# A change to a kernel

A Trainium2 kernel in raw Bass. Each change is traced through the code before it is run; then its result is given, and at the end why.

## The inputs

From the reference program:

~~~python
D_MODEL = 1024
BATCH = 1
SEQ = 512
DEPTH = 2
DEC_BATCH = 8
DEC_SEQ = 1
PAST_LEN = 2048
PAGE_SIZE = 128
N_EVEN = (DEPTH + 1) // 2
N_ODD = DEPTH // 2
HG_HEADS = 4
HG_DK = 128
HG_DV = 128
HG_CHUNK = 64
MLA_HEADS = 4
Q_LORA = 384
KV_LORA = 256
NOPE_DIM = 128
ROPE_DIM = 64
V_DIM = 128
ROPE_THETA = 10000.0
MLA_SCALE = (NOPE_DIM + ROPE_DIM) ** -0.5
Q_BLOCK = 128
CONV_DIM = D_MODEL
CONV_WIDTH = 31
PEER_HEADS = 8
N_KEYS = 128
N_EXPERTS = N_KEYS * N_KEYS
PEER_DK = 256
PEER_HALF = PEER_DK // 2
PEER_TOPK = 16
PEER_BLOCK = 256
DN_ALPHA = (2 * DEPTH) ** 0.25
DN_BETA = (8 * DEPTH) ** -0.25
LN_EPS = 1e-5
RMS_EPS = 1e-6
HG_QK_W = HG_HEADS * HG_DK
HG_V_W = HG_HEADS * HG_DV
MIX_IN_SIZES = (HG_QK_W, HG_QK_W, HG_V_W, HG_V_W, Q_LORA, KV_LORA, ROPE_DIM)
MIX_IN = sum(MIX_IN_SIZES)
SPLIT_POINTS = [int(v) for v in np.cumsum(MIX_IN_SIZES)[:-1]]
MIX_OUT = HG_V_W + MLA_HEADS * V_DIM
kernel_name = 'hybrid_hgrn2_mla_conformer_peer_step'
~~~

The reference program's inputs, by name, type and shape:

~~~text
x_prompt: float32 [1, 512, 1024]
x_sample: float32 [8, 1, 1024]
cache_mla_latent: float32 [1, 160, 128, 256]
cache_mla_krope: float32 [1, 160, 128, 64]
state_hgrn: float32 [1, 8, 4, 128, 128]
state_conv: float32 [1, 8, 30, 1024]
page_table: int32 [8, 16]
hg_lb_logits: float32 [3, 512]
mix_w_in: float32 [1, 1024, 2752]
mla_q_norm: float32 [1, 384]
mla_w_uq: float32 [1, 384, 768]
mla_kv_norm: float32 [1, 256]
mla_w_ukv: float32 [1, 256, 4, 256]
hg_out_norm: float32 [1, 128]
mix_w_out: float32 [1, 1024, 1024]
conv_w_pw1: float32 [1, 1024, 2048]
conv_b_pw1: float32 [1, 2048]
conv_w_dw: float32 [1, 31, 1024]
conv_b_dw: float32 [1, 1024]
conv_ln_g: float32 [1, 1024]
conv_ln_b: float32 [1, 1024]
conv_w_pw2: float32 [1, 1024, 1024]
conv_b_pw2: float32 [1, 1024]
peer_w_q: float32 [2, 1024, 2048]
peer_sub_keys: float32 [2, 2, 8, 128, 128]
peer_u: float32 [2, 16384, 1024]
peer_v: float32 [2, 16384, 1024]
ln_g: float32 [2, 2, 1024]
ln_b: float32 [2, 2, 1024]
~~~

## The kernel

This version passes the check below. Parts that the changes do not touch are left out, as marked.

~~~python
from contextlib import ExitStack
import concourse.bass as bass
import numpy as np
from concourse import mybir
F32 = mybir.dt.float32
F32R = mybir.dt.float32r
U32 = mybir.dt.uint32
I32 = mybir.dt.int32
ALU = mybir.AluOpType
ACT = mybir.ActivationFunctionType
AX = mybir.AxisListType
P = 128
D = 1024
KC = D // P
TP, TS = 512, 8
# ... lines 16 to 22 stand in the diff
CL, NCH = 128, 4
QL, KVL, ROPE = 384, 256, 64
QC, CC = QL // P, KVL // P
PAST, PAGE = 2048, 128
# ... lines 27 to 31 left out
NK = 128
# ... lines 33 to 42 left out
GB = 8
NG = NK // GB
QT = 32
TD = 448
# ... lines 47 to 58 stand in the diff
ZERO, FILLS = 1024, 8
RING, LAG = 8, 4
STARTS = tuple(t * TT for t in range(NP)) + (TD,)
SHARES = ((0, SQ // 2), (SQ // 2, SQ), (SQ, (SQ + NQ) // 2), ((SQ + NQ) // 2, NQ))
# ... lines 63 to 65 left out
VEC = {}
# ... lines 67 to 74 left out
def bc(ap, axis, n):
    a = ap.unsqueeze(axis)
    shape = list(a.shape)
    shape[axis] = n
    return a.broadcast_to(shape)
def halves(ap):
    return ap.rearrange("p (a t) -> p a t", a=2)
def wait(eng, sem, value):
    eng.wait_ge(sem, value)
    if not isinstance(value, int):
        eng.nop(nofuse=True)
class Chain:
    def __init__(self, eng, sem):
        self.eng, self.sem, self.n = eng, sem, 0
    def __call__(self, ins, base=0):
        self.n += 1
        ins.then_inc(self.sem, 1)
        wait(self.eng, self.sem, base + self.n)
class Stage:
# ... lines 94 to 96 left out
        self.ctx.__enter__()
        return self
    def __exit__(self, *a):
        if self.sems and a[0] is None:
# ... lines 101 to 109 stand in the diff
        return self.sems[-1]
    def block(self):
        return self.nc.Block()
def load_ahead(sp, loads, fetched):
# ... lines 114 to 123 left out
def load_constants(nc, a, k, arrive):
    with Stage(nc, "load") as s:
        zeroed = s.sem("zeroed")
        filled = s.sem("filled")
        with s.block() as block:
# ... lines 129 to 140 left out
            def _(g):
# ... lines 142 to 145 left out
                g.iota(k.iota[:], pattern=[[1, P]], base=0, channel_multiplier=0,
                       allow_small_or_imprecise_dtypes=True).then_inc(filled, 1)
                g.wait_ge(filled, 2)
class Clearing:
# ... lines 150 to 157 left out
    def part(self, pool, n):
        w = NK * NS * TT // ZERO // FILLS
        pool.dma_start(self.table[:, w * n:w * (n + 1)], bc(self.zero[:], 1, w)).then_inc(self.cleared, 16)
    def end(self, pool):
        pool.wait_ge(self.cleared, 16 * FILLS)
def linear(nc, k, name, w, rhs, out, m, kc, residual=False, bias=None, arrive=None, clear=None, norm=None):
    with Stage(nc, name) as s:
        slab = k.ring
        slab_h = s.sb("slab_h", [P, 2, kc, P], F32R, align=LINE)
        slab_l = s.sb("slab_l", [P, 2, kc, P], F32R, align=LINE)
        rhs_h = s.sb("rhs_h", [P, kc, 2, TW], F32R, align=LINE)
        rhs_l = s.sb("rhs_l", [P, kc, 2, TW], F32R, align=LINE)
# ... lines 170 to 182 left out
        with s.block() as block:
# ... lines 184 to 192 left out
            def _(sp):
                for b in range(2):
                    if norm:
                        sp.dma_start(slab[:, b], w[b]).then_inc(landed[b], 16)
                    else:
                        sp.sem_inc(landed[b], 16)
                with sp.Fori(0, m // 2 - 1) as i:
                    for b in range(2):
                        wait(sp, slab_split, 2 * i + b + 1)
# ... lines 202 to 225 left out
            def _(act):
                def high(i, b):
                    act.wait_ge(landed[b], 16 * i + 16)
                    act.activation(slab_h[:, b], slab[:, b], ACT.Copy).then_inc(slab_high, 1)
# ... lines 230 to 236 left out
                for c in range(0 if norm else kc):
                    if arrive:
                        act.wait_ge(arrive.rows[c], 16)
                    act.activation(rhs_h[:, c, :, 0:TH], halves(rhs[:, c]), ACT.Copy).then_inc(rhs_high, 1)
                if residual:
                    act.activation(out[:], k.x[:], ACT.Copy, scale=ALPHA).then_inc(scaled, 1)
# ... lines 243 to 250 left out
            def _(v):
                def low(i, b):
                    v.wait_ge(slab_high, 2 * i + b + 1)
                    v.tensor_tensor(slab_l[:, b], slab[:, b], slab_h[:, b].bitcast(F32), ALU.subtract
                                    ).then_inc(slab_split, 1)
                def collect(i, b):
# ... lines 257 to 259 left out
                    if bias is not None:
                        at = VEC[bias] + 2 * i + b
                        ins = v.scalar_tensor_tensor(o, banks, k.vec[:, bass.ds(at, 1)], o, ALU.add, ALU.add)
# ... lines 263 to 267 left out
                v.sem_inc(psum_free, 2)
# ... lines 269 to 273 left out
                for c in range(0 if norm else kc):
                    v.wait_ge(rhs_high, c + 1)
                    v.tensor_tensor(rhs_l[:, c, :, 0:TH], halves(rhs[:, c]), rhs_h[:, c, :, 0:TH].bitcast(F32), ALU.subtract).then_inc(rhs_split, 1)
# ... lines 277 to 291 left out
class Norm:
# ... lines 293 to 324 left out
    def centre(self, v):
        v.memset(self.eps[:], LN_EPS).then_inc(self.eps_ready, 1)
        for h in range(2):
            v.wait_ge(self.mean_ready, h + 1)
            for c in range(0, KC, 2):
                rows = self.rows[:, c:c + 2, self.part[h]]
                v.tensor_tensor(rows, rows, bc(self.k.ps[:, h, 0:TH], 1, 2), ALU.subtract).then_inc(self.centred, 1)
    def scale(self, v):
# ... lines 333 to 339 left out
        def times(h, *pairs):
            for c in pairs:
                rows = self.rows[:, c:c + 2, self.part[h]]
                v.tensor_tensor(rows, rows, bc(self.rstd[:, self.part[h]], 1, 2), ALU.mult).then_inc(self.normed, 1)
        def low(h, c):
            if self.low is not None:
                v.wait_ge(self.out_high, KC // 2 * h + c // 2 + 1)
                v.tensor_tensor(self.low[:, c:c + 2, h, 0:TH], self.out[:, c:c + 2, self.part[h]],
                                self.high[:, c:c + 2, h, 0:TH].bitcast(F32), ALU.subtract).then_inc(self.out_split, 1)
# ... lines 349 to 415 left out
class Kept:
    def __init__(self, nc, ctx):
        def sb(name, shape, dt=F32):
            return ctx.enter_context(nc.sbuf_tensor(name, shape, dt))
# ... lines 420 to 424 left out
        self.iota = sb("iota", [P, P])
        self.ring = sb("ring", [P, 2, KC, P])
        self.ps = ctx.enter_context(nc.psum_tensor("ps", [P, 8, 512], F32))
    def col(self, name, j=0):
        at = VEC[name] + j
        return self.vec[:, at:at + 1]
def recurrence(nc, k, a, proj, cat):
    ON_ACT = 5
    with Stage(nc, "rec") as s:
# ... lines 434 to 476 left out
        with s.block() as block:
# ... lines 478 to 497 left out
            def _(act):
# ... lines 499 to 515 left out
                for level in range(ON_ACT, LEVELS):
# ... lines 517 to 519 left out
                    for b in range(0, CL, 2 * m):
                        rows, cols = slice(b, b + m), slice(b + m, b + 2 * m)
# ... lines 522 to 525 left out
                act.activation(kt[:, 2:4].rearrange("s h c d -> s h (c d)"), k.ps[:, 2:4, :], ACT.Copy).then_inc(kt_act, 1)
# ... lines 527 to 530 left out
            def _(v):
# ... lines 532 to 535 left out
                v.tensor_tensor(lb[:, 0:3], logit, bc(lb[:, 3], 1, 3), ALU.subtract).then_inc(lb_m, 1)
# ... lines 537 to 554 left out
                v.tensor_tensor(fs[:], fs[:], bc(lb[:, 4], 2, TS), ALU.add).then_inc(fs_ready, 1)
# ... lines 556 to 604 left out
                for c in range(NCH):
# ... lines 606 to 609 left out
                    else:
                        v.wait_ge(state_ready, c)
                        last = pre[:].rearrange("p h (c t) -> p h c t", t=CL)
# ... lines 613 to 688 left out
def norms(nc, k, proj, cat, ckv, rstd, ahead):
# ... lines 690 to 692 left out
    with Stage(nc, "norms") as s:
# ... lines 694 to 706 left out
        with s.block() as block:
# ... lines 708 to 734 left out
            def _(v):
# ... lines 736 to 747 left out
                v.sem_inc(inverse, 1)
# ... lines 749 to 757 left out
def latent_queries(nc, k, a, proj, wuq, wuk, qn, qabs, qpe, qodd, kpe, ckv, pages, ct, landed):
    with Stage(nc, "lq") as s:
# ... lines 760 to 762 left out
        plain = s.sb("plain", [P, T])
# ... lines 764 to 773 left out
        with s.block() as block:
            @block.sync
            def _(sp):
                for half in range(2):
# ... lines 778 to 780 left out
                    sp.dma_start(plain[p], proj[0:ROPE, 3 * H + QC + CC, :]).then_inc(tables, 16)
# ... lines 782 to 795 left out
            def _(pe):
# ... lines 797 to 806 left out
                for pair in range(H // 2):
                    for sw in range(2):
                        pe.wait_ge(free, n - 1)
                        at = H * P + sw * H * ROPE + pair * P
# ... lines 811 to 859 left out
def attention(nc, k, a, qabs, qpe, qodd, kpe, ckv, proj, pages, ct, landed):
# ... lines 861 to 869 left out
    NS = TS * H
# ... lines 871 to 876 left out
    with Stage(nc, "pa") as s:
# ... lines 878 to 896 left out
        add = s.sb("add", [P, CC, TS, H])
# ... lines 898 to 928 left out
        S, PT, R, SC, TR, O = 0, 1, 2, 3, 5, 7
        with s.block() as block:
# ... lines 931 to 945 left out
            def _(pe):
# ... lines 947 to 984 left out
                def prompt_out(n):
# ... lines 986 to 988 left out
                    for i, (qb, h) in enumerate(items[n]):
                        for c in range(CC):
                            at = i * KVL + c * P
# ... lines 992 to 1012 left out
                for c in range(CC):
                    pe.matmul(k.ps[:, O, 0:NS], k.ones[:], prod[:, c].rearrange("p n h -> p (n h)"),
                              start=(c == 0), stop=False)
                pe.matmul(k.ps[:, O, 0:NS], k.ones[0:ROPE, :], prod[0:ROPE, CC].rearrange("p n h -> p (n h)"),
# ... lines 1017 to 1031 left out
                pe.transpose(k.ps[:, PT, 0:TS], wpad[:].rearrange("n g x -> n (g x)"), k.ident[0:TS, 0:TS])
                pe.matmul(k.ps[:, PT, P:P + NS], k.ones[0:TS, :], dg8[:].rearrange("n m h -> n (m h)"), start=True, stop=True
# ... lines 1034 to 1042 left out
            def _(v):
# ... lines 1044 to 1087 left out
                for c in range(CC):
                    v.tensor_tensor(prod[:, c], qa[:, c, :, 0:H], bc(ckv[:, c, TP:T], 2, H), ALU.mult)
                v.tensor_tensor(prod[0:ROPE, CC], qa[0:ROPE, CC, :, 0:H], bc(kpe[0:ROPE, TP:T], 2, H), ALU.mult).then_inc(prod_ready, 1)
# ... lines 1091 to 1095 left out
                v.tensor_copy(snew[:].rearrange("p n h -> p (n h)"), k.ps[:, O, 0:NS]).then_inc(new_read, 1)
                v.wait_ge(new_read, 1)
                chain(v.tensor_tensor(pick8[:], snew[0:TS].rearrange("m n h -> m h n"), bc(k.ident[0:TS, 0:TS], 1, H), ALU.mult))
# ... lines 1099 to 1117 left out
                v.tensor_tensor(w8[:, 0:NGR], sm, bc(m8[:], 1, NGR), ALU.subtract)
                v.tensor_tensor(w8[:, NGR], new8[:], m8[:], ALU.subtract).then_inc(w_shifted, 1)
# ... lines 1120 to 1124 left out
                v.tensor_tensor(wpad[:, :, 0:H], w8[:, 0:NGR], bc(z8[:], 1, NGR), ALU.mult)
                chain(v.tensor_tensor(m8[:], z8[:], w8[:, NGR], ALU.mult))
                v.tensor_tensor(dg8[:], bc(m8[:], 1, TS), bc(k.ident[0:TS, 0:TS], 2, H), ALU.mult).then_inc(w_ready, 1)
                v.wait_ge(w_turned, 1)
                v.tensor_tensor(wrow[:], bc(k.ps[:, PT, 0:TS], 2, H), bc(sel[:], 1, TS), ALU.mult).then_inc(wrow_ready, 1)
                for c in range(CC):
                    ins = v.tensor_tensor(add[:, c], bc(ckv[:, c, TP:T], 2, H),
                                          k.ps[:, PT, P:P + NS].rearrange("p (n h) -> p n h", n=TS), ALU.mult)
                chain(ins)
                v.wait_ge(merged, 1)
                for c in range(CC):
                    v.tensor_tensor(olat[:, :, c, TP:T].rearrange("p h n -> p n h"), add[:, c],
                                    k.ps[:, SC + c, 0:NS].rearrange("p (n h) -> p n h", n=TS), ALU.add)
            @block.scalar
            def _(act):
# ... lines 1140 to 1149 left out
                for n in range(TS):
# ... lines 1151 to 1158 left out
                    act.activation(spt, k.ps[:, PT, :], ACT.Copy).then_inc(spt_ready, 1)
# ... lines 1160 to 1230 left out
class Overlay:
    def __init__(self, nc, s, name, size):
        self.nc, self.name = nc, f"{s.name}_{name}"
        self.at = (nc.sbuf_base + LINE - 1) // LINE * LINE
        self.end = self.at + size
        s.sb(name, [P, size // 4], align=LINE)
    def row(self):
        return Row(self)
class Row:
    def __init__(self, over):
        self.over, self.at = over, over.at
    def sb(self, name, shape, dt=F32):
        n = 4
        for d in shape[1:]:
            n *= d
        t = self.over.nc.alloc_sbuf_tensor_at(f"{self.over.name}_{name}", shape, dt, offset=self.at)
        self.at += (n + 31) // 32 * 32
        assert self.at <= self.over.end, (name, self.at - self.over.end)
        return t
def peer_layer(nc, k, a, layer):
    with Stage(nc, f"peer{layer}") as s:
        xh = s.sb("xh", [P, KC, 2, TW], F32R, align=LINE)
# ... lines 1253 to 1259 stand in the diff
        crest = s.sb("crest", [TT, PH, NCAND])
        best = s.sb("best", [TT, PH, TOPK])
        expd = s.sb("expd", [TT, PH, TOPK])
        pos = s.sb("pos", [TT, PH, TOPK], U32)
        part = s.sb("part", [TT, PH, TOPK], U32)
        shift = s.sb("shift", [TT, 2, PH, TOPK], U32)
        is_b = s.sb("is_b", [TT, PH, TOPK])
        ra = s.sb("ra", [TT, PH, TOPK])
        rb = s.sb("rb", [TT, PH, TOPK])
        pick = s.sb("pick", [TT, PH * TOPK, TOPK])
# ... lines 1270 to 1275 stand in the diff
        place = s.sb("place", [TT, NS])
        pair_of = s.sb("pair_of", [TT, P])
        v_idx = s.sb("v_idx", [TT, P], U32)
        h_idx = s.sb("h_idx", [TT, P], U32)
# ... lines 1280 to 1282 left out
        over = Overlay(nc, s, "over_s", 4 * D + LINE)
        first = over.row()
        gate_s = first.sb("gate_s", [TT, NS, P])
        at_gate = first.sb("at_gate", [TT, NS, P], U32)
        low_i = first.sb("low_i", [TT, P], U32)
# ... lines 1288 to 1292 left out
        act = s.sb("act", [P, 4, T], align=LINE)
        over = Overlay(nc, s, "over_x", 4 * RING * D)
        first = over.row()
        xl = first.sb("xl", [P, KC, 2, TW], F32R)
        values = first.sb("values", [TT, NT, HP, TOPK])
        ranks = first.sb("ranks", [TT, NT, HP, TOPK])
        rows = over.row().sb("rows", [TT, RING, D])
# ... lines 1300 to 1307 stand in the diff
        al = then.sb("al", [P, 2, TP], F32R)
        over = Overlay(nc, s, "over_b", 33280)
        first = over.row()
        slab_h = first.sb("slab_h", [P, 2, KC, P], F32R)
        slab_l = first.sb("slab_l", [P, 2, KC, P], F32R)
        keys = first.sb("keys", [P, HP, NK])
        q = first.sb("q", [P, 2, NT * TT])
        rest = first.sb("rest", [TT, NT, NK])
        top = first.sb("top", [TT, NT, TOPK])
        topi = first.sb("topi", [TT, NT, TOPK], U32)
        then = over.row()
        g = then.sb("g", [P, 2, NK, QT])
# ... lines 1320 to 1327 left out
        gates_of = (a["gates"].rearrange("g n j i t -> (g n j i t)")[0:NG * NK * GB * (TD - NS * TT)]
# ... lines 1329 to 1332 left out
        iota16 = k.iota[0:TT, 0:TOPK]
# ... lines 1334 to 1354 left out
        turned = s.sem("turned")
        cols_ready = s.sem("cols_ready")
        cols_copied = s.sem("cols_copied")
        one_made = s.sem("one_made")
# ... lines 1359 to 1364 stand in the diff
        scattered = [s.sem(f"scattered{t}") for t in range(NS)]
        idx_made = s.sem("idx_made")
        rows_landed = [s.sem(f"rows_landed{b}") for b in range(RING)]
        picked_landed = [s.sem(f"picked_landed{b}") for b in range(2)]
# ... lines 1369 to 1378 left out
        with s.block() as block:
            @block.sync
            def _(sp):
                def load(n, b):
                    wait(sp, split_done, n - 1)
                    sp.dma_start(u[:, b % 2], a["peer_u"][bass.ds(layer * NK + n, 1)]
                                 .rearrange("o p k e -> (o p) k e")).then_inc(landed[b % 2], 16)
                def load_v(m, b):
                    wait(sp, split_done, NK + m - 1)
                    sp.dma_start(u[:, b % 2].rearrange("p k e -> p (k e)"), a["peer_v"][bass.ds(layer * NK + m, 1)]
                                 .rearrange("o e d -> (o e) d")).then_inc(landed[b % 2], 16)
                def store(n, b):
                    wait(sp, gelu_ready, n + 3)
                    sp.dma_start(a["hidden"][bass.ds(n, 1)].rearrange("o p t -> (o p) t"), act[:, b % 4]
                                 ).then_inc(hid_stored[b % 4], 16)
# ... lines 1394 to 1400 stand in the diff
                def load_gates(grp, par, c):
                    q0, q1 = SHARES[c]
                    if c < 2:
                        src = summed_of[bass.ds(grp, 1), :, q0:q1]
# ... lines 1405 to 1408 left out
                def load_hid(m, b):
                    if isinstance(m, int) and m < 4:
                        sp.wait_ge(hid_stored[b % 4], 16 * (NK // 4) + 16)
                    else:
                        wait(sp, gated_ready, m - 3)
# ... lines 1414 to 1422 left out
                def find(i, b, slabs_left=True):
                    n = 4 * i + b
                    if slabs_left:
                        wait(sp, slab_split, n + 1)
# ... lines 1427 to 1435 left out
                def plain(n, b):
                    load(n + LOAD, b + LOAD)
                    store(n, b)
                with sp.Fori(FIND // 4, ONES // 4) as i:
                    for b in range(4):
                        plain(4 * i + b, b)
                for b in range(4):
# ... lines 1443 to 1453 stand in the diff
                        store_gates(PT * t + pieces - 1, (pieces - 1) % 2, b)
                for t in range(NP - 1 - NS):
                    tile(t, BATCHES)
                tile(NP - 1 - NS, LAST)
                with sp.Fori((TAIL + PLAIN) // 4, READY // 4) as i:
                    for b in range(4):
                        plain(4 * i + b, b)
                for n in range(READY, NK):
# ... lines 1462 to 1466 left out
                    if n == READY:
                        for b in range(2):
                            sp.wait_ge(g_stored[b], 64 * ((NQ - SQ + 1 - b) // 2) + 64)
                        for t in range(NS):
# ... lines 1471 to 1476 left out
                def out(grp, par, b, last=False):
                    m = GB * grp + b
                    if not last or b + LOW < GB:
                        load_hid(m + LOW, b + LOW)
                    if not last or b + LOAD < GB:
                        load_v(m + LOAD, b + LOAD)
                def refill(grp, par, c):
                    wait(sp, gated_ready, GB * (grp + 1))
# ... lines 1485 to 1552 left out
            def _(pe):
                def project(s, b, first=False):
                    pe.wait_ge(slab_split, s + 1)
                    pe.wait_ge(q_copied, s + 1)
                    for h in range(2):
                        for c in range(KC):
                            if first:
# ... lines 1560 to 1581 left out
                def turn_picks(n):
                    pe.wait_ge(ijg_ready, n + 1)
                    for c in range(3):
                        mm = pe.transpose(turn[:, c], ijg[:, c], k.ident[:])
# ... lines 1586 to 1598 stand in the diff
                pe.wait_ge(q_cleared, 1)
                with pe.Fori(0, HP // 4 - 1) as i:
                    for b in range(4):
                        project(4 * i + b + 1, b + 1)
# ... lines 1603 to 1609 left out
                with pe.Fori(FIND // 4, ONES // 4) as i:
                    for b in range(4):
                        hidden(4 * i + b, b)
                def tile(t, batches):
                    first = ONES + PER_TILE * t
                    for b in range(PLAIN - 1):
                        hidden(first + b, b)
                    turn_picks(t + NS + 1)
                    hidden(first + PLAIN - 1, PLAIN - 1)
                    with pe.Fori(0, batches // 4) as v:
                        for b in range(4):
                            gates(BATCHES * t + 4 * v + b, b)
                            hidden(first + PLAIN + 4 * v + b, b)
                for t in range(NP - 1 - NS):
                    tile(t, BATCHES)
                tile(NP - 1 - NS, LAST)
# ... lines 1626 to 1628 left out
                def out(m, b, first=False, last=False):
                    pe.wait_ge(split_done, NK + m + 1)
                    pe.wait_ge(a_ready, m + 1)
                    for c in chunks:
                        if first and c in (0, 2):
                            pe.wait_ge(gelu_ready, NK + 1 + c // 2)
                        o = k.ps[:, c, 0:TD]
                        pe.matmul(o, ul[:, b % 4, c], ah[:, b % 2, 0:TD], start=first, stop=False)
                        pe.matmul(o, uh[:, b % 4, c], al[:, b % 2, 0:TD], start=False, stop=False)
                        mm = pe.matmul(o, uh[:, b % 4, c], ah[:, b % 2, 0:TD], start=False, stop=last)
                        if last:
# ... lines 1640 to 1646 stand in the diff
                    for b in range(4):
                        out(4 * i + b, b)
                for m in range(NK - 4, NK):
                    out(m, m, False, m == NK - 1)
# ... lines 1651 to 1656 left out
            def _(act_e):
                def slab_top(s, b):
                    act_e.wait_ge(slab_landed[b % 2], 8 * (s - b % 2) + 16)
                    if not isinstance(s, int) or s >= 2:
                        act_e.wait_ge(summed, s - 1)
                    act_e.activation(slab_h[:, b % 2], slab[:, b % 2], ACT.Copy).then_inc(slab_high, 1)
                def high(n, b, behind_gelu=False):
                    act_e.wait_ge(landed[b % 2], 8 * (n - b % 2) + 16)
                    if not behind_gelu and (not isinstance(n, int) or n >= 4):
                        act_e.wait_ge(block_done, n - 3)
                    act_e.activation(uh[:, b % 4], u[:, b % 2], ACT.Copy).then_inc(high_done, 1)
                def gelu(n, b):
                    act_e.wait_ge(block_done, n + 1)
                    act_e.wait_ge(hid_stored[b % 4], 4 * (n - b % 4) + 16)
                    act_e.activation(halves(act[:, b % 4]), hidden_of[b % 2], ACT.Gelu).then_inc(gelu_ready, 1)
                def copy_q(s, b):
# ... lines 1673 to 1688 stand in the diff
                    act_e.sem_inc(g_stored[b], 64)
                norm.squares(act_e)
                slab_top(0, 0)
                norm.outputs(act_e)
# ... lines 1693 to 1696 left out
                def find(i, b, last=False):
                    n = 4 * i + b
                    if not last or b + 2 < 4:
                        slab_top(n + 2, b + 2)
                    high(n + LOW, b + LOW, behind_gelu=True)
                    if not last or b + 1 < 4:
                        copy_q(n + 1, b + 1)
                    gelu(n, b)
                with act_e.Fori(0, HP // 4 - 1) as i:
# ... lines 1706 to 1709 left out
                def exponentials(n):
                    act_e.wait_ge(centred, n + 1)
                    act_e.activation(expd[:], expd[:], ACT.Exp).then_inc(exped, 1)
                for n in range(FIND, ONES):
                    high(n + LOW, n + LOW)
                    gelu(n, n)
                    if n % 8 == 4:
                        exponentials((n - FIND) // 8)
                def plain(n, b):
                    high(n + LOW, b + LOW)
                    gelu(n, b)
                def tile(t, last=False):
                    first = ONES + PER_TILE * t
                    for b in range(PLAIN):
# ... lines 1724 to 1732 stand in the diff
                for t in range(NP - 1 - NS):
                    tile(t)
                tile(NP - 1 - NS, True)
                with act_e.Fori(TAIL // 4, NK // 4) as i:
                    for b in range(4):
                        plain(4 * i + b, b)
                for m in range(4):
                    high(NK + m + LOW, m + LOW)
                with act_e.Fori(1, NK // 4 - 1) as i:
# ... lines 1742 to 1745 left out
            def _(v):
                def slab_low(s, b):
                    v.wait_ge(slab_high, s + 1)
                    v.tensor_tensor(slab_l[:, b % 2], slab[:, b % 2], slab_h[:, b % 2].bitcast(F32), ALU.subtract
                                    ).then_inc(slab_split, 1)
                def low(n, b):
                    v.wait_ge(high_done, n + 1)
                    v.tensor_tensor(ul[:, b % 4], u[:, b % 2], uh[:, b % 4].bitcast(F32), ALU.subtract).then_inc(split_done, 1)
                v.memset(q[:, :, T:NT * TT], 0.0).then_inc(q_cleared, 1)
                v.sem_inc(score_free, 1)
# ... lines 1756 to 1761 left out
                def search(i, b, chain, base):
                    s = 4 * i + b
                    sc = score
                    wait(v, score_ready, s + 3)
# ... lines 1766 to 1773 left out
                    wait(v, score_free, s + 2)
# ... lines 1775 to 1783 left out
                def find(i, last=False):
                    chain = Chain(v, link)
                    for b in range(4):
                        if not last or b + 2 < 4:
# ... lines 1788 to 1794 left out
                def select(piece, n, t, chain, base):
# ... lines 1796 to 1799 left out
                    def equal(r):
                        chain(v.tensor_tensor(pick[:], bc(r[:].rearrange("t h r -> t (h r)"), 2, TOPK),
                                              bc(iota16, 1, PH * TOPK), ALU.is_equal), base)
                    def weigh(p):
                        chain(v.tensor_tensor(wide, wide, bc(rank[:, :, p, :], 2, TOPK), ALU.mult), base)
                    if piece == 0:
                        v.tensor_tensor(cand[:, :, 0:CANDA * 16].rearrange("t h (x y) -> t h x y", y=16),
                                        bc(val[:, :, 0, 0:CANDA], 3, 16), bc(val[:, :, 1, :], 2, CANDA), ALU.add)
                        chain(v.tensor_tensor(cand[:, :, CANDA * 16:NCAND].rearrange("t h (x y) -> t h x y", y=4),
                                              bc(val[:, :, 0, CANDA:16], 3, 4), bc(val[:, :, 1, 0:4], 2, CANDB), ALU.add), base)
# ... lines 1810 to 1812 left out
                    elif piece in (1, 2):
                        for h in range(4 * piece - 4, 4 * piece):
# ... lines 1815 to 1817 left out
                    elif piece == 3:
# ... lines 1819 to 1821 left out
                    elif piece == 4:
# ... lines 1823 to 1825 left out
                        v.tensor_tensor(expd[:], best[:], bc(best[:, :, 0], 2, TOPK), ALU.subtract).then_inc(centred, 1)
                    elif piece == 5:
# ... lines 1828 to 1831 left out
                        v.tensor_tensor(ra[:], shift[:, 1], shift[:, 0], ALU.subtract)
                        chain(v.tensor_single_scalar(pos[:], pos[:], 15, ALU.bitwise_and), base)
                        v.tensor_scalar(ra[:], ra[:], -12.0, None, ALU.add)
                        chain(v.tensor_tensor(rb[:], part[:], pos[:], ALU.subtract), base)
                    elif piece == 6:
# ... lines 1837 to 1840 left out
                    elif piece == 7:
                        equal(ra)
                    elif piece == 8:
                        weigh(0)
                    elif piece == 9:
                        chain(v.tensor_reduce(ijg[:, 0], pick[:], AX.X, ALU.add), base)
                    elif piece == 10:
                        equal(rb)
                    elif piece == 11:
                        weigh(1)
                    elif piece == 12:
# ... lines 1852 to 1855 left out
                        v.tensor_tensor(ijg[:, 2].rearrange("t (h r) -> t h r", h=PH), expd[:], bc(total[:], 2, TOPK),
                                        ALU.mult).then_inc(ijg_ready, 1)
                STEPS = 18
                def choose(n, t, first, base):
                    chain = Chain(v, elink)
                    for b in range(8):
                        low(first + b + LOW, b + LOW)
                        for piece in ((0,), (1, 2), (3, 4), (5, 6), (7, 8), (9, 10), (11, 12), ())[b]:
                            select(piece, n, t, chain, base)
                    assert chain.n == STEPS, chain.n
                v.tensor_tensor(number[:], k.ident[:], k.iota[:], ALU.mult).then_inc(idx_made, 1)
# ... lines 1867 to 1873 left out
                v.scalar_tensor_tensor(place[:, 0:1], group[:], float((GB - 1) * QT), token[:], ALU.mult, ALU.add
                                       ).then_inc(idx_made, 1)
                v.wait_ge(idx_made, 5)
                for t in range(1, NS):
# ... lines 1878 to 1880 left out
                for t in range(NS):
                    choose(t, t, FIND + 8 * t, STEPS * t)
                    at, made = at_gate[:, t], 6 + 3 * t
# ... lines 1884 to 1886 left out
                    v.tensor_scalar(pair_of[:], ijg[:, 1], float(SQ * GB * QT), place[:, t:t + 1], ALU.mult, ALU.add
# ... lines 1888 to 1890 left out
                    v.scalar_tensor_tensor(pair_of[:], ijg[:, 0], float(NK * SQ * QT), pair_of[:], ALU.mult, ALU.add
                                           ).then_inc(idx_made, 1)
                    v.wait_ge(idx_made, made + 2)
                    v.scalar_tensor_tensor(pair_of[:], low_i[:], float(QT - NK * SQ * QT), pair_of[:], ALU.mult, ALU.add
                                           ).then_inc(idx_made, 1)
                    v.wait_ge(idx_made, made + 3)
                    v.tensor_copy(at, pair_of[:]).then_inc(at_ready, 1)
                made = 6 + 3 * NS
                v.wait_ge(at_ready, NS)
                choose(NS, NP, FIND + 8 * NS, STEPS * NS)
                v.wait_ge(ijg_ready, NS + 1)
# ... lines 1902 to 1905 left out
                v.tensor_scalar(pair_of[:], pair_of[:], float(T), float(TD), ALU.mult, ALU.add).then_inc(idx_made, 1)
                v.wait_ge(idx_made, made + 2)
                v.tensor_scalar(h_idx[:], pair_of[:], token[:], None, ALU.add).then_inc(idx_ready, 1)
                v.wait_ge(idx_ready, 1)
# ... lines 1910 to 1921 stand in the diff
                    first = ONES + PER_TILE * t
                    for b in range(PLAIN + LAST if last else PER_TILE):
                        if b < PLAIN:
                            low(first + b + LOW, b + LOW)
# ... lines 1926 to 1937 stand in the diff
                for t in range(NP - 1 - NS):
                    tile(t)
                tile(NP - 1 - NS, True)
                def product(m, b, par):
# ... lines 1942 to 1946 left out
                    if not isinstance(m, int) or m:
                        wait(v, a_ready, m)
# ... lines 1949 to 1951 left out
                def split(m, b):
                    v.wait_ge(block_done, NK + m - 1)
                    wait(v, gated_ready, m + 1)
                    v.tensor_copy(ah[:, b % 2, 0:TD], gated[:, 0:TD]).then_inc(a_high, 1)
                    wait(v, a_high, m + 1)
                    v.tensor_tensor(al[:, b % 2, 0:TD], gated[:, 0:TD], ah[:, b % 2, 0:TD].bitcast(F32), ALU.subtract
                                    ).then_inc(a_ready, 1)
                def add_pick(n, b):
                    if b % 8 == 0:
# ... lines 1961 to 1963 left out
                        wait(v, weight_made, n + 8)
# ... lines 1965 to 1972 left out
                    else:
                        wait(v, pick_done, n)
# ... lines 1975 to 2004 left out
def pointwise_conv(nc, k, a, y):
# ... lines 2006 to 2009 left out
    with Stage(nc, "convin") as t:
# ... lines 2011 to 2014 left out
        rhs_h = t.sb("rhs_h", [P, KC, 2, TW], F32R, align=LINE)
        rhs_l = t.sb("rhs_l", [P, KC, 2, TW], F32R, align=LINE)
# ... lines 2017 to 2040 left out
        def banks(c, b):
            at = 4 * (c % 2) + 2 * b
            return k.ps[:, at:at + 2, 0:TH]
        with t.block() as block:
# ... lines 2045 to 2093 left out
            def _(act):
                def high(c, b):
# ... lines 2096 to 2098 left out
                    act.activation(slab_h[:, b], slab[:, b], ACT.Copy).then_inc(slab_high, 1)
                def diagonals(j):
                    for n in range(ON_PE):
                        if j > 1:
                            act.wait_ge(diag_used, ON_PE * (j - 2) + n + 1)
                        act.activation(diag[:, j % 2, n], k.ident[:], ACT.Copy, scale=k.col("w_dw", (ON_DVE + n) * CW + j)
# ... lines 2105 to 2125 left out
            def _(v):
                chain = Chain(v, link)
                def low(c, b):
                    v.wait_ge(slab_high, 2 * c + b + 1)
                    v.tensor_tensor(slab_l[:, b], slab[:, b], slab_h[:, b].bitcast(F32), ALU.subtract).then_inc(slab_split, 1)
# ... lines 2131 to 2146 left out
                def samples():
# ... lines 2148 to 2152 left out
                    for c in range(KC):
                        ws = k.vec[:, VEC["w_dw"] + c * CW:VEC["w_dw"] + (c + 1) * CW]
                        ins = v.tensor_tensor(prod[:, c], exts[:, c], bc(ws, 1, TS), ALU.mult)
                    chain(ins)
                    chain(v.tensor_reduce(y[:, :, TP:T], prod[:], AX.X, ALU.add))
                    v.tensor_tensor(y[:, :, TP:T], y[:, :, TP:T], bc(k.vec[:, VEC["b_dw"]:VEC["b_dw"] + KC], 2, TS), ALU.add)
# ... lines 2159 to 2164 left out
                at = 0
                for c in range(KC):
# ... lines 2167 to 2169 left out
                    for n in range(at, at + share):
                        tap(*taps[n])
                    at += share
# ... lines 2173 to 2175 left out
                    for n in range(at, at + share):
                        tap(*taps[n])
                    at += share
# ... lines 2179 to 2210 left out
def _layout(i):
# ... lines 2212 to 2230 left out
    def cols(w):
# ... lines 2232 to 2258 left out
def kernel(**inputs):
# ... lines 2260 to 2264 left out
    for n, shape in _OUTS.items():
        a[n] = nc.dram_tensor(n, shape, F32, kind="ExternalOutput").ap()
    for n, shape in _SCRATCH.items():
# ... lines 2268 to 2270 left out
    tok = [o[n].transpose(2, 1, 0).reshape(T, -1) for n in ("y", "new_lat")] + [o["new_kpe"].T]
# ... lines 2272 to 2279 left out
~~~

## The check

Each version is built for the chip and then run in the instruction-level simulator with its race detector on. The run must end, and the outputs must be finite and agree with the reference within bounds. A version can fail by a data race, a semaphore race, a deadlock, NaN or inf, wrong values, a read of memory that it has not written, or a refusal by the build. The simulator fills memory that was never written with NaN and refuses most reads of bytes that still belong to an earlier tile. The race detector takes semaphore waits and drains, with what follows from them, as order. Queue order serves between TensorE's matmuls and transposes, except in the row-tile case below; on another engine it does not order a compute instruction's write after an earlier compute instruction's read, whatever the distance. It also counts as data races, when nothing orders them, two engines on one PSUM bank and 32-partition quadrant, reads included; two matmuls from different row tiles of one tiling mode into one bank and quadrant; and two Pool instructions in which different Q7 cores both read or both write the same 16 partitions, the cores being counted from each operand's start partition. A wait on an engine's compute instruction covers its earlier compute instructions. Most reads of SBUF or PSUM bytes last written under another tensor's name are refused, padding included.

## Change 1, to the kernel above

~~~diff
--- before.py
+++ after.py
@@ -16,7 +16,7 @@
 T = TP + TS
 TH = T // 2
 LINE = 128
-TW = (4 * TH + LINE - 1) // LINE * (LINE // 4)
+TW = (4 * TH + 63) // 64 * 16
 TT, NT = 128, 5
 NP = NT - 1
 H = 4
@@ -47,12 +47,14 @@
 TG = T - TD
 NQ = TD // QT
 PT = TT // QT
-BT = 8
+BT = 4
 FIND, PLAIN, BATCHES = 16, 4, TT // BT
 PER_TILE = PLAIN + BATCHES
 NS = 2
 SQ = NS * PT
-ONES = FIND + (NS + 2) * BT
+CHOICE = 8
+BP = QT // 4
+ONES = FIND + (NS + 2) * CHOICE
 LAST = (TD - (NP - 1) * TT) // BT
 TAIL = ONES + (NP - 1 - NS) * PER_TILE + PLAIN + LAST
 READY = NK - 16
@@ -101,9 +103,10 @@
             self.nc.clear_and_free_semaphores(self.sems)
             self.nc.all_engine_barrier()
         return self.ctx.__exit__(*a)
-    def sb(self, name, shape, dt=F32, align=None):
-        if align and self.nc.sbuf_base % align:
-            self.sb(name + "_gap", [P, (align - self.nc.sbuf_base % align) // 4])
+    def sb(self, name, shape, dt=F32, align=None, phase=0):
+        gap = (phase - self.nc.sbuf_base) % align if align else 0
+        if gap:
+            self.sb(name + "_gap", [P, gap // 4])
         return self.ctx.enter_context(self.nc.sbuf_tensor(f"{self.name}_{name}", shape, dt))
     def sem(self, name):
         self.sems.append(self.nc.alloc_semaphore(name=f"{self.name}_{name}"))
@@ -1253,7 +1256,7 @@
         peer_experts(nc, k, a, layer, xh)
 def peer_experts(nc, k, a, layer, xh):
     with Stage(nc, f"experts{layer}") as s:
-        u = s.sb("u", [P, 2, KC, P], align=LINE)
+        u = s.sb("u", [P, 2, KC, P], align=LINE, phase=LINE // 2)
         uh = s.sb("uh", [P, 4, KC, P], F32R)
         ul = s.sb("ul", [P, 4, KC, P], F32R)
         cand = s.sb("cand", [TT, PH, NCAND])
@@ -1270,6 +1273,8 @@
         ijg = s.sb("ijg", [TT, 3, PH * TOPK])
         total = s.sb("total", [TT, PH])
         cols = s.sb("cols", [P, 3, TT])
+        col_h = s.sb("col_h", [P, TT], F32R)
+        col_hl = s.sb("col_hl", [P, TT, 2])
         number = s.sb("number", [TT, P])
         token = s.sb("token", [TT, 1])
         group = s.sb("group", [TT, 1], U32)
@@ -1300,8 +1305,9 @@
         over = Overlay(nc, s, "over_a", 4 * KC * T)
         sq = over.row().sb("sq", [P, KC, T])
         first = over.row()
-        onej = first.sb("onej", [P, 2, BT, NK])
+        onej = first.sb("onej", [P, 2, BT, NK], F32R)
         onei = first.sb("onei", [P, 2, BT, NK])
+        gate_hl = first.sb("gate_hl", [P, 2, BT, 2, NK], F32R)
         then = over.row()
         gated = then.sb("gated", [P, TP])
         ah = then.sb("ah", [P, 2, TP], F32R)
@@ -1359,6 +1365,7 @@
         one_ready = s.sem("one_ready")
         g_ready = s.sem("g_ready")
         g_free = s.sem("g_free")
+        top_copied = s.sem("top_copied")
         g_stored = [s.sem(f"g_stored{b}") for b in range(2)]
         idx_ready = s.sem("idx_ready")
         at_ready = s.sem("at_ready")
@@ -1394,7 +1401,7 @@
                 def store_gates(piece, par, c):
                     n = NG // 4
                     if c == 0:
-                        wait(sp, g_free, 2 * PT * piece + 2 * PT + 2)
+                        wait(sp, g_free, BP * piece + BP + 1)
                     sp.dma_start(gates_of[n * c:n * c + n, :, bass.ds(piece, 1)].rearrange("g j o i t -> j g (o i t)"),
                                  g[:, par, n * GB * c:n * GB * (c + 1)].rearrange("j (g i) t -> j g (i t)", i=GB)
                                  ).then_inc(g_stored[par], 16)
@@ -1443,11 +1450,11 @@
                     plain(ONES + b, b)
                 def tile(t, batches):
                     first = ONES + PER_TILE * t + PLAIN
-                    pieces = batches // PT
+                    pieces = batches // BP
                     for v in range(pieces):
-                        for b in range(PT):
-                            plain(first + PT * v + b, b)
-                            if v:
+                        for b in range(BP):
+                            plain(first + BP * v + b, b)
+                            if v and b < 4:
                                 store_gates(PT * t + v - 1, (v - 1) % 2, b)
                     for b in range(PT):
                         plain(first + batches + b, b)
@@ -1586,13 +1593,12 @@
                     mm.then_inc(turned, 1)
                 def gates(n, b):
                     pe.wait_ge(one_ready, n + 1)
-                    for m in range(2):
-                        pe.wait_ge(g_free, 2 * n + m + 1)
-                        for e in range(4):
-                            mm = pe.matmul(k.ps[:, 4 + m, e * NK:(e + 1) * NK], onej[:, b % 2, 4 * m + e], onei[:, b % 2, 4 * m + e],
-                                           start=True, stop=True)
-                        mm.then_inc(g_ready, 1)
-                pe.sem_inc(g_ready, 4)
+                    pe.wait_ge(g_free, n + 1)
+                    for e in range(BT):
+                        mm = pe.matmul(k.ps[:, 4 + e // 2, e % 2 * 2 * NK:(e % 2 + 1) * 2 * NK], onej[:, b % 2, e],
+                                       gate_hl[:, b % 2, e].rearrange("n p i -> n (p i)"), start=True, stop=True)
+                    mm.then_inc(g_ready, 1)
+                pe.sem_inc(g_ready, 2)
                 norm.means(pe)
                 project(0, 0, True)
                 pe.wait_ge(keys_landed, 16)
@@ -1640,7 +1646,7 @@
                             mm.then_inc(chunk_done, 1)
                     if not last:
                         mm.then_inc(block_done, 1)
-                pe.wait_ge(g_free, 2 * ((NP - 1 - NS) * BATCHES + LAST) + 2)
+                pe.wait_ge(g_free, (NP - 1 - NS) * BATCHES + LAST + 1)
                 for m in range(4):
                     out(m, m, m == 0)
                 with pe.Fori(1, NK // 4 - 1) as i:
@@ -1673,16 +1679,18 @@
                     act_e.wait_ge(summed, s + 1)
                     act_e.wait_ge(score_ready, s + 1)
                     act_e.activation(halves(q[:, b % 2, 0:T]), q_of, ACT.Copy).then_inc(q_copied, 1)
-                def copy_gates(n, b, v):
-                    for m in range(2):
-                        act_e.wait_ge(g_ready, 2 * n + m + 5)
-                        at = BT * (b % PT) + 4 * m
-                        act_e.activation(g[:, v % 2, :, at:at + 4], k.ps[:, 4 + m, :].rearrange("j (t i) -> j i t", t=4), ACT.Copy
-                                         ).then_inc(g_free, 1)
+                def copy_gates(n, t, at):
+                    piece = at // BP
+                    if at % BP == 0:
+                        act_e.wait_ge(g_stored[piece % 2], 64 * (2 * t + piece // 2) + 64)
+                    act_e.wait_ge(g_ready, n + 3)
+                    some = g[:, piece % 2, :, BT * (at % BP):BT * (at % BP) + BT].rearrange("j i (m e) -> j i m e", m=2)
+                    act_e.activation(some, k.ps[:, 4:6, :].rearrange("j m (e p i) -> j p i m e", e=2, p=2)[:, 0], ACT.Copy
+                                     ).then_inc(top_copied, 1)
                 act_e.sem_inc(q_copied, 1)
                 act_e.sem_inc(score_ready, 2)
                 act_e.sem_inc(gelu_ready, 2)
-                act_e.sem_inc(g_free, 2)
+                act_e.sem_inc(g_free, 1)
                 for b in range(4):
                     act_e.sem_inc(hid_stored[b], 16)
                 for b in range(2):
@@ -1724,9 +1732,7 @@
                         plain(first + b, b)
                     for v in range((LAST if last else BATCHES) // 4):
                         for b in range(4):
-                            if b == 0:
-                                act_e.wait_ge(g_stored[v % 2], 64 * (2 * t + v // 2) + 64)
-                            copy_gates(BATCHES * t + 4 * v + b, b, v)
+                            copy_gates(BATCHES * t + 4 * v + b, t, 4 * v + b)
                             plain(first + PLAIN + 4 * v + b, b)
                         if v == 1 and not last:
                             exponentials(t + NS + 2)
@@ -1910,12 +1916,18 @@
                 choose(NS + 1, NS, FIND + 8 * NS + 8, STEPS * (NS + 1))
                 def one_hot(n, at, b):
                     tok = slice(at, at + BT)
-                    v.wait_ge(g_ready, 2 * n + 2)
+                    v.wait_ge(g_ready, n + 1)
                     v.tensor_tensor(onej[:, b % 2], bc(k.iota[:], 1, BT), bc(cols[:, 1, tok], 2, NK), ALU.is_equal)
                     v.tensor_tensor(onei[:, b % 2], bc(k.iota[:], 1, BT), bc(cols[:, 0, tok], 2, NK), ALU.is_equal
                                     ).then_inc(one_made, 1)
                     wait(v, one_made, n + 1)
-                    v.tensor_tensor(onei[:, b % 2], onei[:, b % 2], bc(cols[:, 2, tok], 2, NK), ALU.mult).then_inc(one_ready, 1)
+                    v.tensor_tensor(gate_hl[:, b % 2], bc(onei[:, b % 2], 2, 2), bc(col_hl[:, tok], 3, NK), ALU.mult
+                                    ).then_inc(one_ready, 1)
+                def take_gates(n, t, at):
+                    v.wait_ge(top_copied, n + 1)
+                    some = g[:, at // BP % 2, :, BT * (at % BP):BT * (at % BP) + BT].rearrange("j i (m e) -> j i m e", m=2)
+                    v.tensor_tensor(some, some, k.ps[:, 4:6, :].rearrange("j m (e p i) -> j p i m e", e=2, p=2)[:, 1], ALU.add
+                                    ).then_inc(g_free, 1)
                 PIECES = {0: 0, 1: 1, 2: 2, 4: 3, 5: 4, 7: 5, 9: 6, 10: 7, 12: 8, 13: 9, 15: 10, 16: 11, 19: 12}
                 def tile(t, last=False):
                     chain = Chain(v, elink)
@@ -1926,12 +1938,18 @@
                         if b == PLAIN - 1:
                             v.wait_ge(turned, t + 1)
                             v.tensor_copy(cols[:], turn).then_inc(cols_copied, 1)
-                            wait(v, cols_copied, t + 1)
+                            wait(v, cols_copied, 3 * t + 1)
+                            v.tensor_copy(col_h[:], cols[:, 2]).then_inc(cols_copied, 1)
+                            wait(v, cols_copied, 3 * t + 2)
+                            v.tensor_copy(col_hl[:, :, 0], col_h[:].bitcast(F32))
+                            v.tensor_tensor(col_hl[:, :, 1], cols[:, 2], col_h[:].bitcast(F32), ALU.subtract).then_inc(cols_copied, 1)
+                            wait(v, cols_copied, 3 * t + 3)
                         at = b - PLAIN + 1
-                        if 0 <= at < BATCHES:
+                        if 0 <= at < (LAST if last else BATCHES):
                             one_hot(BATCHES * t + at, BT * at, at)
                         if b >= PLAIN:
                             low(first + b + LOW, b + LOW)
+                            take_gates(BATCHES * t + b - PLAIN, t, b - PLAIN)
                         if not last and b in PIECES:
                             select(PIECES[b], t + NS + 2, t + NS + 1, chain, STEPS * (t + NS + 2))
                     assert last or chain.n == STEPS
~~~

### Trace

1. Hunks in order.
   - `TW` goes from 288 to 272.
   - `BT` goes from 8 to 4. `CHOICE` and `BP` are new; `ONES`, `LAST`, `TAIL` and `PER_TILE` follow.
   - `Stage.sb` gains `phase`, and `u` uses phase 64.
   - New tiles: `col_h`, `col_hl`, and `gate_hl` in overlay `over_a`. `onej` becomes F32R.
   - New semaphore `top_copied`. The `g_free` counts per batch are halved.
   - SP: `store_gates` wait and the `tile` loop.
   - PE: `gates` in banks 4 and 5, and the `out` guard.
   - ACT: `copy_gates`, initial `g_free`, and where it is called.
   - DVE: `one_hot`, new `take_gates`, three `cols_copied` per tile.

2. Constants. T = 520 and TH = 260, so `TW` = 17*16 = 272, which still covers 0:260. BATCHES = 32, BP = 8, PER_TILE = 36. ONES = 16 + 4*8 = 48, as before. LAST = (448-384)/4 = 16. TAIL = 48+36+4+16 = 104 and READY = 112. SP's later loop is `Fori(27, 28)`, blocks 108 to 111.

3. Do the engines visit the same blocks? SP: 48..51, then 32+4 blocks for tile 0 (52..87), then 16+4 for tile 1 (88..107); the Fori starts at 108. ACT: 36 and 20 blocks, ending at 104 = TAIL. DVE: `PLAIN + LAST` = 20 in the last tile. PE: 4 + 32, then 4 + 16. SP's `b` reaches 7, but it is used as `b % 2`, `b % 4` and `b + LOAD`, and each start is a multiple of 4. The counts agree. Some loops after TAIL are left out.

4. Alignment and space. The row pitch of `xh` becomes 1088 B and `uh` starts at 64 mod 128. The Trainium skill asks element alignment only, 4 B here. With phase 0, the gap formula gives what `Overlay.at` computes. In `over_a`: onej 2*4*128*4 = 4096, onei 4096, gate_hl 8192, sum 16384 ≤ 16640. In `over_x`: xl shrinks to 17408. Outside overlays `col_h` and `col_hl` add 1536 B while `xh` gives back 1024 B, plus gaps of 128 B in all. The stage total cannot be formed from the printed lines, so a small risk stays.

5. Shapes. `bc(onei[:, b % 2], 2, 2)` is [P,4,2,128]; `bc(col_hl[:, tok], 3, NK)` is [P,4,2,128]; output gate_hl[:, b%2] matches. Three free dims already occur in the `cand` add. PE: e = 0..3 goes to bank 4 + e//2, columns 0:256 or 256:512, each inside one 2 KiB bank. Reading "j m (e p i) -> j p i m e" gives p = 0 high, p = 1 low; token m*2+e lands at BT*(at%BP)+m*2+e. Each start=True clears bits, not data, and nothing accumulates. VectorE takes one PSUM input; both matmul operands are F32R.

6. Values. onej and the high half are exact in F32R, because `col_h` is already rounded. The low half is the residue, rounded once more. Does the split lose too much? ACT copies the high sum and DVE adds the low one, so the error is that of a rounded residue. Within bounds.

7. Tile columns. Tile 0: cols copy makes `cols_copied` 1, col_h 2, the subtraction 3, each waited. The unincremented `col_hl[:, :, 0]` copy precedes the subtraction, so wait 3 covers it. Tile 1 waits for 4, 5, 6. May tile 1 overwrite `cols` and `col_hl` while a multiply of tile 0 reads them? `v.wait_ge(turned, 2)` stands in front; PE's second turn follows gates(31), which waited for `one_ready` 32. Ordered.

8. Gate handshake, first trips. `g_ready` starts at 2, `g_free` at 1. one_hot(0) waits 1 and one_hot(1) waits 2, both met by the initial increment. gates(0) waits one_ready 1 and g_free 1, giving g_ready 3. copy(0) waits 3, giving top_copied 1. take(0) waits 1, giving g_free 2. gates(1) waits 2. Could DVE's increment meet the initial wait instead of ACT's? take(0) descends from gates(0), so no.
   Middle, n = 20: gates waits g_free 21, i.e. take(19). copy waits g_ready 23. one_hot(20) waits 21, i.e. gates(18) done, the last reader of its slot. The next write of `onei` is also covered, as gates(18) waited for multiply 18.
   Last, n = 47: take gives g_free 49; `out` waits 32+16+1 = 49.

9. PSUM banks 4 and 5: PE, ACT and DVE each hold them in turn through g_ready, top_copied and g_free, so ACT's and DVE's reads never overlap. `gated` and `ah` later land on onej and onei; DVE's take(47) already depends on gates(47). `turn` for tile 1 comes after hidden waits on `split_done`.

10. `g` storing. Piece 0 waits `BP*0+BP+1` = 9, i.e. take(7). Piece 5 waits 49, i.e. take(47). ACT's at%8 = 0 waits: tile 0 piece 2 asks 128, which is piece 0 stored; tile 1 piece 0 asks 192, pieces 0 and 2. Final `g_stored` is 256 each, matching 64*3+64. The store waits on DVE's add, which covers ACT's copy transitively.

11. Is there a cycle? SP at block 8v waits for take(8v-1). That follows low of block 8v-1+LOW; its load was issued before, and ACT's high for it follows copy(8v-1). ACT's copy(8v) waits only for piece v-2, stored one piece earlier. SP's `store` of block 8v waits its gelu, after copy(8v), which of DVE's takes needs those up to take(8v-1) only. No loop.
    `exponentials` still runs after ACT v = 1, at block 11, after copy(7). copy(7) needs take(6), at DVE b = 10 in front of that step's select. The old code needed one_hot(7), also at b = 10, so a left-out `exped` wait cannot sit earlier than before. `high` at block 11+LOW needs loads that SP issues before its first gate wait, at block 12.

12. Weighing. Ordering, shapes and counts all close. The riskiest new access is DVE's in-place add on `g` with its read of banks 4 and 5; `v.wait_ge(top_copied, n + 1)` and PE's `pe.wait_ge(g_free, n + 1)` close it. What remains is the unseen space total and left-out lines. The forecast is a pass.

Verdict before the run: it passes the check (chance of passing: 80 in 100).

### Result

The version passed the check.

## Why change 1 passed

A near version failed with a data race:

~~~text
RaceCondition: Single-core race (core 0)
WRITE(experts0_over_a_onei_4552) without proper synchronization with prior op READ(experts0_over_a_onei_4552) which is DVE instruction #1200, but this WRITE is only synchronized with DVE instructions through #1199.
Prior Instruction I-11917 : DVE TensorTensor wait:S[experts0_one_made]>=1 out=[dt.float32r@experts0_over_a_gate_hl_4553_set:[[2048, 128], [1, 1024]]] in=[dt.float32@experts0_over_a_onei_4552_set:[[512, 128], [128, 4], [0, 2], [1, 128]], dt.float32@experts0_col_hl_set:[[256, 128], [1, 8], [0, 128]]] op=AluOpType.mult  update:S[experts0_one_ready]++1
[cut]
~~~

From that version to this one:

~~~diff
--- before.py
+++ after.py
@@ -1307,5 +1307,5 @@
         first = over.row()
         onej = first.sb("onej", [P, 2, BT, NK], F32R)
-        onei = first.sb("onei", [P, BT, NK])
+        onei = first.sb("onei", [P, 2, BT, NK])
         gate_hl = first.sb("gate_hl", [P, 2, BT, 2, NK], F32R)
         then = over.row()
@@ -1919,8 +1919,8 @@
                     v.wait_ge(g_ready, n + 1)
                     v.tensor_tensor(onej[:, b % 2], bc(k.iota[:], 1, BT), bc(cols[:, 1, tok], 2, NK), ALU.is_equal)
-                    v.tensor_tensor(onei[:], bc(k.iota[:], 1, BT), bc(cols[:, 0, tok], 2, NK), ALU.is_equal
+                    v.tensor_tensor(onei[:, b % 2], bc(k.iota[:], 1, BT), bc(cols[:, 0, tok], 2, NK), ALU.is_equal
                                     ).then_inc(one_made, 1)
                     wait(v, one_made, n + 1)
-                    v.tensor_tensor(gate_hl[:, b % 2], bc(onei[:], 2, 2), bc(col_hl[:, tok], 3, NK), ALU.mult
+                    v.tensor_tensor(gate_hl[:, b % 2], bc(onei[:, b % 2], 2, 2), bc(col_hl[:, tok], 3, NK), ALU.mult
                                     ).then_inc(one_ready, 1)
                 def take_gates(n, t, at):
~~~

The easiest place to break is the reuse of `onei`: one DVE instruction writes it, and the multiply behind it reads it to make `gate_hl`. By the check's rule, queue order on DVE does not order a write after an earlier read.

In this version `onei[:, b % 2]` has two slots, so one_hot(n) overwrites what multiply n-2 read. `v.wait_ge(g_ready, n + 1)` closes that. `g_ready` starts at 2, so n+1 means gates(n-2) has completed, and gates(n-2) waited for `one_ready` n-1, which is multiply n-2.

The near version had one slot, `onei = first.sb("onei", [P, BT, NK])`. There one_hot(n) overwrote what multiply n-1 had read, and the same wait reaches only n-2. The message fits: the prior read is the multiply waiting `one_made>=1`, so n = 0. The write, likely one_hot(1), passes its wait for 2 on PE's initial increment. It is ordered only through DVE #1199, while the read is #1200.

On a chip. No chip run of this version is shown, and a pass in the simulator leaves that open.

The trace in hindsight. The forecast was right. Step 8 decided it: "gates(18) waited for multiply 18" is the order that two slots need at n = 20. The near version had that order too, but its single slot needed multiply 19 covered, which the wait does not reach. Step 12 named the `g` add as riskiest, though the near version's fault lay in `onei`.

Recounted: `g_free` ends at 1+48 = 49, `g_stored` at 64+3*64 = 256 per parity, `over_a` holds 16384 of 16640 B.

Step 9's sentence on `turn` and `hidden` rests on left-out lines, as do step 4's stage total and part of step 11. The pass settles the space, the absence of a cycle in the simulator, and the accuracy on the test's inputs.

To carry over. When a scratch tile is written and then read on the same vector queue in a pipelined loop, count which earlier iteration's read the next write's semaphore wait covers, and compare that distance with the number of slots.
